# A change to a kernel

A Trainium2 kernel in Tile. Each change is traced through the code before it is run; then its result is given, and at the end why.

## The inputs

From the reference program:

~~~python
D_MODEL = 1024
BATCH = 1
SEQ = 2048
DEPTH = 2
GRID_W = 64
CTX_LEN = 256
HEAD_DIM = 64
MIX_WIDTH = D_MODEL
GROUP_WIDTH = MIX_WIDTH // 2
N_Q_HEADS = GROUP_WIDTH // HEAD_DIM
N_KV_HEADS = N_Q_HEADS // 4
KV_WIDTH = N_KV_HEADS * HEAD_DIM
HYENA_WIDTH = GROUP_WIDTH
HYENA_ORDER = 2
HYENA_SHORT_CONV = 3
HYENA_EMB = 33
HYENA_HIDDEN = 64
HYENA_DECAY_TARGET = 1e-2
HYENA_SHORT_DECAY_PCT = 0.3
HYENA_LONG_DECAY_PCT = 1.5
Q_BLOCK = 128
WINDOW = 128
NA_ROWS = 8
NA_COLS = 16
ROPE_THETA = 10000.0
EPS = 1e-6
NEG_INF = -1e30
N_EVEN = (DEPTH + 1) // 2
N_ODD = DEPTH // 2
EVEN_SPLITS = (GROUP_WIDTH, KV_WIDTH, KV_WIDTH, (HYENA_ORDER + 1) * HYENA_WIDTH, GROUP_WIDTH, HYENA_WIDTH)
ODD_SPLITS = (GROUP_WIDTH, KV_WIDTH, KV_WIDTH, GROUP_WIDTH, GROUP_WIDTH, GROUP_WIDTH, GROUP_WIDTH, GROUP_WIDTH)
IN_WIDTH = sum(EVEN_SPLITS)
kernel_name = "hybrid_flow_backbone"
_drawn_inputs = setup_inputs
def setup_inputs(seed: int = 0) -> dict:
    key = jax.random.key(seed)
    keys = iter(jax.random.split(key, 32))
    def nrm(shape, std):
        return std * jax.random.normal(next(keys), shape, jnp.float32)
    n_filter_out = HYENA_ORDER * 2 * HYENA_WIDTH
    n_hy_in = (HYENA_ORDER + 1) * HYENA_WIDTH
    return {
        'x': nrm((BATCH, SEQ, D_MODEL), 1.0),
        'c': nrm((BATCH, D_MODEL), 1.0),
        'ctx': nrm((BATCH, CTX_LEN, D_MODEL), 1.0),
        'c_ctx': nrm((D_MODEL,), 1.0),
        'norm_g': 1.0 + nrm((DEPTH, D_MODEL), 0.1),
        'w_ada': nrm((DEPTH, D_MODEL, 3 * D_MODEL), D_MODEL ** -0.5),
        'b_ada': nrm((DEPTH, 3 * D_MODEL), 0.01),
        'w_in': nrm((DEPTH, D_MODEL, IN_WIDTH), D_MODEL ** -0.5),
        'w_out': nrm((DEPTH, MIX_WIDTH, D_MODEL), MIX_WIDTH ** -0.5),
        'glob_q_norm': 1.0 + nrm((N_EVEN, HEAD_DIM), 0.1),
        'glob_k_norm': 1.0 + nrm((N_EVEN, HEAD_DIM), 0.1),
        'hy_conv_w': nrm((N_EVEN, HYENA_SHORT_CONV, n_hy_in), HYENA_SHORT_CONV ** -0.5),
        'hy_conv_b': nrm((N_EVEN, n_hy_in), 0.01),
        'hy_w1': nrm((N_EVEN, HYENA_EMB, HYENA_HIDDEN), HYENA_EMB ** -0.5),
        'hy_b1': nrm((N_EVEN, HYENA_HIDDEN), 0.01),
        'hy_w2': nrm((N_EVEN, HYENA_HIDDEN, HYENA_HIDDEN), HYENA_HIDDEN ** -0.5),
        'hy_b2': nrm((N_EVEN, HYENA_HIDDEN), 0.01),
        'hy_freq': 1.0 + nrm((N_EVEN, HYENA_HIDDEN), 0.1),
        'hy_w3': nrm((N_EVEN, HYENA_HIDDEN, n_filter_out), HYENA_HIDDEN ** -0.5),
        'hy_skip': nrm((N_EVEN, HYENA_ORDER, HYENA_WIDTH), 0.5),
        'win_q_norm': 1.0 + nrm((N_ODD, HEAD_DIM), 0.1),
        'win_k_norm': 1.0 + nrm((N_ODD, HEAD_DIM), 0.1),
        'win_sink': nrm((N_ODD, N_Q_HEADS), 0.5),
        'nat_q_norm': 1.0 + nrm((N_ODD, HEAD_DIM), 0.1),
        'nat_k_norm': 1.0 + nrm((N_ODD, HEAD_DIM), 0.1),
        'nat_rpb': nrm((N_ODD, N_Q_HEADS, 2 * NA_ROWS - 1, 2 * NA_COLS - 1), 0.1),
    }
def setup_inputs(seed=0):
    import zlib
    import numpy as np
    out = dict(_drawn_inputs(seed))
    spreads = {}
    factors = {'ctx': 8.0,
     'glob_q_norm': 8.0,
     'glob_k_norm': 8.0,
     'win_q_norm': 8.0,
     'win_k_norm': 21.414,
     'win_sink': 8.0,
     'nat_q_norm': 8.0,
     'nat_k_norm': 8.0,
     'nat_rpb': 200.0}
    for name, (base, spread) in spreads.items():
        noise = np.random.default_rng([zlib.crc32(name.encode()), seed]).standard_normal(out[name].shape)
        drawn = base * np.exp(spread * noise) if base else spread * noise
        out[name] = jnp.asarray(drawn.astype(out[name].dtype))
    for name, factor in factors.items():
        out[name] = (out[name] * factor).astype(out[name].dtype)
    return out
~~~

## The kernel

This version passes the check below. Parts that the changes do not touch are left out, as marked.

~~~python
import math
from contextlib import ExitStack
import numpy as np
import concourse.bass as bass
from concourse import mybir
from concourse.masks import make_identity
F32 = mybir.dt.float32
BF16 = mybir.dt.bfloat16
F32R = mybir.dt.float32r
AF = mybir.ActivationFunctionType
ALU = mybir.AluOpType
AX = mybir.AxisListType
PSUM = bass.MemoryType.PSUM
DRAM = bass.MemoryType.DRAM
P = 128
# ... lines 16 to 29 left out
def kern(ctx, tc, nc, I, C, out):
    cp = ctx.enter_context(tc.tile_pool(name="cp", bufs=1))
    dr = ctx.enter_context(tc.tile_pool(name="dr", bufs=1, space=DRAM))
    V, S, G, T = nc.vector, nc.scalar, nc.gpsimd, nc.tensor
    ident = cp.tile([P, P], F32, tag="ident", name="ident")
    make_identity(nc, ident)
    ones = cp.tile([P, P], F32, tag="ones", name="ones")
# ... lines 37 to 47 left out
    S.activation(th, cc, AF.Tanh, scale=0.5)
    V.scalar_tensor_tensor(out=th, in0=th, scalar=1.0, in1=cc, op0=ALU.add, op1=ALU.mult)
    for j in range(2):
        V.tensor_scalar(out=sil[:, :, j], in0=th[:, j, :], scalar1=0.5, scalar2=None, op0=ALU.mult)
# ... lines 52 to 67 left out
        for kt in range(8):
# ... lines 69 to 75 left out
        pt = ps.tile([P, 4, P], F32, tag=tags[0], name=f"adat_{layer}", bufs=tags[1])
# ... lines 77 to 88 left out
    def rsqrt(sb, y, v, w, tag, bufs=2):
# ... lines 90 to 92 left out
        V.tensor_tensor(out=t, in0=v, in1=y, op=ALU.mult)
        V.tensor_tensor(out=t, in0=t, in1=y, op=ALU.mult)
        V.tensor_scalar(out=t, in0=t, scalar1=-0.5, scalar2=1.5, op0=ALU.mult, op1=ALU.add)
        V.tensor_tensor(out=y, in0=y, in1=t, op=ALU.mult)
    def cmul(sb, Y, pX, pH, real0, nb=2):
        lo, hi = slice(0, 64), slice(64, P)
        X = sb.tile([P, 512], F32, tag="cmX", name="cmX", bufs=nb)
        A = sb.tile([P, 512], F32, tag="cmt", name="cmt", bufs=nb)
        S.copy(A, pX)
        S.copy(X[lo], pX[hi])
        S.copy(X[hi], pX[lo])
        V.tensor_tensor(out=A, in0=pH, in1=A, op=ALU.mult)
        V.tensor_tensor(out=X, in0=pH, in1=X, op=ALU.mult)
        V.tensor_tensor(out=Y[lo], in0=A[lo], in1=A[hi], op=ALU.subtract)
        V.tensor_tensor(out=Y[hi], in0=X[lo], in1=X[hi], op=ALU.add)
        if real0:
            V.tensor_copy(Y[0:1], A[0:1])
            V.tensor_copy(Y[64:65], A[64:65])
    fA = dr.tile([2, 64, 64, 512], F32, tag="fA", name="fA")
# ... lines 112 to 114 left out
    v0 = dr.tile([18, P, P], F32, tag="v0", name="v0")
# ... lines 116 to 118 left out
    zD = dr.tile([16, P, 512], F32, tag="zD", name="zD")
    XA = dr.tile([2, 64, 64, 512], F32, tag="XA", name="XA")
    XC = dr.tile([2, 32, 2, 64, 512], F32, tag="XC", name="XC")
# ... lines 122 to 134 left out
        V.tensor_reduce(out=ss[:, :nh], in_=sq[:, :n].rearrange("p (h d) -> p h d", d=64), axis=AX.X, op=ALU.add)
        V.tensor_scalar(out=ss[:, :nh], in0=ss[:, :nh], scalar1=1.0 / 64, scalar2=EPS, op0=ALU.mult, op1=ALU.add)
# ... lines 137 to 141 left out
        V.tensor_tensor(out=x3, in0=p3, in1=rs[:, :nh].unsqueeze(2).to_broadcast([P, nh, 64]), op=ALU.mult)
# ... lines 143 to 157 left out
        pt = pst.tile([P, 4, P], F32, tag="pt", name=f"pt{tt}", bufs=npt)
# ... lines 159 to 167 left out
        for kt in range(8):
# ... lines 169 to 172 left out
    rings = []
# ... lines 174 to 180 left out
        for kt in range(0, 8, m):
# ... lines 182 to 209 left out
        def gain(self, nm, sc=1.0):
# ... lines 211 to 235 left out
                pt = self.ps.tile([P, 4, P], F32, tag="pt", name="lnpt", bufs=self.npt)
# ... lines 237 to 275 left out
            def f(ps, tt):
                vt = self.rg.tile([P, 512], F32, tag="bo", name="vt", bufs=3)
                S.copy(vt, ps)
                nc.sync.dma_start(dst[tt], vt)
# ... lines 280 to 282 left out
            def f(ps, tt):
                qk_evac(self.sb, self.ps, ps[:, 0:128], 2, tt, dk[:, :, tt * P:(tt + 1) * P], (self.rp, gr), self.npt, self.r0)
                vt = self.sb.tile([P, P], F32, tag="vt", name="vt", bufs=2)
                S.copy(vt, ps[:, 128:256])
                nc.sync.dma_start(dv[tt], vt)
            return f
    def finish_y(sb, y, ft, t0, n, yT=yT, tags=("yhi", "ylo"), bufs=2, eng=None):
        hi = sb.tile([P, 512], F32R, tag=tags[0], name="yhi", bufs=bufs)
        lo = sb.tile([P, 512], F32R, tag=tags[1], name="ylo", bufs=bufs)
        S.copy(hi[:, :n], y)
        (eng or V).tensor_tensor(out=lo[:, :n], in0=y, in1=hi[:, :n].bitcast(F32), op=ALU.subtract)
        nc.sync.dma_start(yT[0, ft, :, t0:t0 + n], hi[:, :n].bitcast(F32))
        nc.sync.dma_start(yT[1, ft, :, t0:t0 + n], lo[:, :n].bitcast(F32))
    half = [slice(0, 64), slice(64, P)]
# ... lines 297 to 302 left out
        return sb.tile([P, 512], F32, tag="s", name=nm, bufs=SC)
# ... lines 304 to 306 left out
        V.tensor_scalar(out=a, in0=ps, scalar1=b, scalar2=fr, op0=ALU.add, op1=ALU.mult)
        V.tensor_scalar(out=k, in0=a, scalar1=1.0 / PI2, scalar2=MAGIC, op0=ALU.mult, op1=ALU.add)
        V.tensor_scalar(out=k, in0=k, scalar1=MAGIC, scalar2=None, op0=ALU.subtract)
        for c in (PIA, PIB):
            V.scalar_tensor_tensor(out=a, in0=k, scalar=-c, in1=a, op0=ALU.mult, op1=ALU.add)
        V.tensor_scalar(out=a, in0=a, scalar1=3.1415925, scalar2=-3.1415925, op0=ALU.min, op1=ALU.max)
# ... lines 313 to 315 left out
    def filter_loads(sb, ztiles):
        zf, ld = {}, []
        D = dict(zf=zf)
        def add(nm, t, *pairs):
            D[nm] = t
            ld.extend((lambda d=d, x=x: nc.sync.dma_start(d, x)) for d, x in pairs)
# ... lines 322 to 350 left out
        ld.append(lambda t=t: nc.sync.dma_start(t, C['dftAf']))
        return D, ld
    rc = [cp.tile([P, 2, 4], F32, tag=f"rc{i}", name=f"rc{i}") for i in range(2)]
    def filters(sb, ps, D):
        zf, w1, pc, w2, dl, dscc, w3, dsc, dA = (D[k] for k in ("zf", "w1", "pc", "w2", "dl", "dscc", "w3", "dsc", "dA"))
# ... lines 356 to 386 left out
        def taps(nq, mm, dcol, behind, ctxt):
# ... lines 388 to 390 left out
            for q in list(range(1, nq)) + [0]:
                dec = scr(sb, "dec")
                S.activation(dec, dl, AF.Exp, scale=dcol[:, q:q + 1])
                for o in range(2):
# ... lines 395 to 408 left out
                    if wait:
                        wait.pop()()
                    if q:
                        wait.append(late)
            if wait:
                wait.pop()()
# ... lines 415 to 450 left out
        def stage_a(o, q, st):
            pA = ps.tile([P, 512], F32, tag="x", name="pA", bufs=3)
            for i, (x, y) in enumerate(three):
                T.matmul(pA, (dAh, dAl)[x], st[y], start=(i == 0), stop=(i == 2))
            ev = scr(sb, "fev")
            cnt[0] += 1
            if cnt[0] % 2:
                V.tensor_copy(ev, pA)
            else:
                S.copy(ev, pA)
            nc.sync.dma_start(fA[o, 2 * q:2 * q + 2].rearrange("j c d -> (j c) d"), ev)
# ... lines 462 to 473 left out
        V.tensor_scalar(out=w[:, 8:12, :], in0=w[:, 8:12, :], scalar1=0.5, scalar2=None, op0=ALU.mult)
# ... lines 475 to 480 left out
        V.scalar_tensor_tensor(out=prm, in0=nat(u[:, 0:n]), scalar=w[:, k, 0:1], in1=prm, op0=ALU.mult, op1=ALU.add)
        V.scalar_tensor_tensor(out=prm, in0=nat(u[:, 2:n + 2]), scalar=w[:, k, 2:3], in1=prm, op0=ALU.mult, op1=ALU.add)
    def quarters(dst, even, odd):
        V.tensor_tensor(out=dst[:, 0], in0=even[:, 0], in1=even[:, 1], op=ALU.add)
        V.tensor_tensor(out=dst[:, 1], in0=even[:, 0], in1=even[:, 1], op=ALU.subtract)
        return [[dst[:, 0]], [dst[:, 1]], [odd[:, 0], odd[:, 1]], [odd[:, 0], odd[:, 1]]]
    def ctx_hyena(sb, ps):
        w = conv_weights(1)
        zc = sb.tile([P, 3, 2, 512], F32, tag="zc", name="zc")
        for part in range(3):
# ... lines 491 to 496 left out
            for t in range(2):
                pt = ps.tile([P, 4, P], F32, tag="x", name="ptc", bufs=3)
# ... lines 499 to 502 left out
        for o in range(2):
            Y = sb.tile([P, 4, 512], F32, tag="Yc", name="Yc", bufs=1)
# ... lines 505 to 510 left out
            hs, xs = quarters(tpc[:, 2:4], even, odd), quarters(sb.tile([P, 2, 512], F32, tag="te", name="xe", bufs=1), src, src)
            for m in range(4):
                dF = sb.tile([P, 2, P], F32, tag="dF", name="dF", bufs=2)
                nc.sync.dma_start(dF, C['dftF'][:, :, m * P:(m + 1) * P])
                pX = ps.tile([P, 512], F32, tag="x", name="pX", bufs=3)
                for kt, x in enumerate(xs[m]):
                    T.matmul(pX, dF[:, kt, :], x, start=(kt == 0), stop=(kt == len(xs[m]) - 1))
                pH = ps.tile([P, 512], F32, tag="x", name="pH", bufs=3)
# ... lines 519 to 521 left out
            zn = zc[:, 0]
# ... lines 523 to 530 left out
        for ct in range(4):
            pt = ps.tile([P, 4, P], F32, tag="x", name="pty", bufs=3)
            for t in range(2):
                T.transpose(pt[:, t, :], src[:, t, ct * P:(ct + 1) * P], ident)
            gt = sb.tile([P, 256], F32, tag="ucx", name="gt", bufs=2)
            nc.sync.dma_start(gt, g0[4 + ct, :, 2048:2304])
            y = sb.tile([P, 256], F32, tag="ucc", name="yc", bufs=5)
            V.tensor_tensor(out=y, in0=pt.rearrange("p a b -> p (a b)")[:, :256], in1=gt, op=ALU.mult)
            finish_y(sb, y, 4 + ct, 2048, 256, tags=("cmX", "cmt"), bufs=1)
    def first_stage(sb):
        dA = sb.tile([P, P], F32, tag="dA", name="dA")
        nc.sync.dma_start(dA, C['dftA'])
        hi = sb.tile([P, P], F32R, tag="dAh", name="dAh")
        lo = sb.tile([P, P], F32R, tag="dAl", name="dAl")
        S.copy(hi, dA)
        V.tensor_tensor(out=lo, in0=dA, in1=hi.bitcast(F32), op=ALU.subtract)
# ... lines 547 to 555 stand in the diff
        w = convw[0] = conv_weights(0)
        dA = first_stage(sb)[0]
        for part, ch in [(p, h) for p in range(2) for h in range(2)]:
            ucs = []
            for ct in (2 * ch, 2 * ch + 1):
                k = part * 4 + ct
                uc = sb.tile([P, 64, 32], F32, tag="uc", name="uc", bufs=4)
# ... lines 563 to 577 left out
            for g in range(0, 16, 2):
                if part == 0:
                    pt = pool2.tile([P, 2, 256], F32, tag="pt", name="ptz", bufs=2)
                else:
                    pt = ps.tile([P, 2, 256], F32, tag="x", name="ptz", bufs=3)
                for i in range(2):
                    for j in range(2):
                        T.transpose(pt[:, i, P * j:P * j + P], ucs[j][:, (g + i) * P:(g + i + 1) * P], ident)
                if part == 1:
                    if g % 4 == 0:
                        zt = etile().rearrange("p (g c) -> p g c", c=256)
                    S.copy(zt[:, g % 4:g % 4 + 2, :], pt)
                    if g % 4:
                        nc.sync.dma_start(zD[g - 2:g + 2, :, cs].rearrange("g p c -> p g c"), zt)
                    continue
                zt = [ztile(g // 2 % 2).rearrange("p (g c) -> p g c", c=256) for _ in range(2)]
                stack(zt, pt)
                ev = etile().rearrange("p (h g c) -> p h g c", h=2, c=256)
                for h in range(2):
                    pA = ps.tile([P, 2, 256], F32, tag="x", name="hpA", bufs=3)
# ... lines 598 to 635 stand in the diff
            for j in (0, 2):
                if j == 0:
                    V.scalar_tensor_tensor(out=y, in0=u[:, j:j + 512], scalar=w[:, k, j:j + 1], in1=y, op0=ALU.mult, op1=ALU.add)
                else:
                    t = sb.tile([P, 512], F32, tag="hzn", name="hx2", bufs=2)
# ... lines 641 to 695 stand in the diff
        def load_k(h):
            G.memset(K2[h][64:65].bitcast(F32), 1.0)
            for s in range(2):
                nc.sync.dma_start(K1[h][64 * s:64 * s + 64].bitcast(F32), qk0[8 + h, 0:64, :])
            nc.sync.dma_start(K2[h][0:64].bitcast(F32), qk0[8 + h, 64:128, :])
        CH = [(c, min(512, 2304 - c)) for c in range(0, 2304, 512)]
        def load_q(qb, hp):
            q1 = sb.tile([P, 2, 512], F32R, tag="Q1", name="Q1", bufs=3)
            q2 = sb.tile([65, 2, 512], F32R, tag="Q2", name="Q2", bufs=3)
            src = qk0[2 * hp:2 * hp + 2, :, qb * 512:qb * 512 + 512].rearrange("h p t -> p h t")
            nc.sync.dma_start(q1.bitcast(F32), src)
            nc.sync.dma_start(q2[0:64].bitcast(F32), src[0:64])
            mx = sb.tile([P, 8, 5], F32, tag="mx", name="mx", bufs=3)
            return q1, q2, mx
        def max_unit(hp, q, i):
            q1, q2, mx = q
# ... lines 712 to 806 stand in the diff
            if i + 1 < n:
                units[i + 1][0]()
            if 0 <= i < n:
                if units[i][1] is not None:
                    units[i][1]()
            if 0 <= i - 2 < n and units[i - 2][2] is not None:
                units[i - 2][2]()
    def gqa(A, load_q, k1, k2, vt, blocks, vblocks, mask, sink, G_, Y_):
        c0 = min(b[0] for b in blocks)
        nk = sum(b[2] for b in blocks)
        D = {}
        def scores(u):
            if u == 0:
                D["q"] = load_q()
                D["p"] = [A.p([P, 4, nk]) for _ in range(2)]
                D["den"] = A.sb.tile([P, 8], F32, tag="gden", name="gden", bufs=3)
                D["mx"] = A.sb.tile([P, 8], F32, tag="gmx", name="gmx", bufs=2)
            q1, q2 = D["q"]
            mx, den = D["mx"], D["den"]
# ... lines 826 to 848 left out
        def values():
            po = A.o("go")
            nv = len(vblocks)
            for i, kt in enumerate(vblocks):
                pT = []
                for kv in range(2):
                    pt = A.t("gpt")
                    for g in range(4):
                        T.transpose(pt[:, g, :], D["p"][kv][:, g, i * P:(i + 1) * P], ident)
                    t = A.pT("gpT")
                    (V.tensor_copy if kv and i % 2 == 0 else S.copy)(t, pt)
                    pT.append(t)
                for kv in range(2):
                    T.matmul(po[64 * kv:64 * kv + 64], vt[:, kt, kv * 64:kv * 64 + 64], pT[kv], start=(i == 0), stop=(i == nv - 1))
            D["po"] = po
            attn_norm(A, D)
# ... lines 865 to 874 left out
        gt = A.gt("ggt")
        for sl, g, _ in parts:
# ... lines 877 to 881 left out
        V.scalar_tensor_tensor(out=gt, in0=pr, scalar=0.5, in1=gt, op0=ALU.mult, op1=ALU.mult)
        y = D["o"]
        G.tensor_tensor(out=y, in0=y, in1=gt, op=ALU.mult)
        hi, lo = A.hl("ahi", F32R), A.hl("alo", F32R)
        S.copy(hi, y)
        G.tensor_tensor(out=lo, in0=y, in1=hi.bitcast(F32), op=ALU.subtract)
        for sl, _, st in parts:
# ... lines 889 to 892 left out
    def ctx_attn(sb, ps):
        q1 = sb.tile([P, 8, 256], F32R, tag="q1", name="cq1")
        nc.sync.dma_start(q1.bitcast(F32), qk0[0:8, :, 2048:2304].rearrange("h p t -> p h t"))
        q2 = sb.tile([P, 4, 256], F32R, tag="q2", name="cq2")
        k1 = sb.tile([P, 2, 256], F32R, tag="k1", name="ck1")
        k2 = sb.tile([P, 256], F32R, tag="k2", name="ck2")
# ... lines 899 to 903 left out
        vt = sb.tile([P, 2, P], F32, tag="v", name="cv")
        nc.sync.dma_start(vt, v0[16:18].rearrange("t p d -> p t d"))
        A = K()
        A.sb = sb
# ... lines 908 to 913 left out
        units = []
# ... lines 915 to 924 left out
    L, Rt = dict(side="left"), dict(side="right")
    stW, stS, stG, stH = ExitStack(), ExitStack(), ExitStack(), ExitStack()
# ... lines 927 to 929 left out
    with stS as st:
        sb = st.enter_context(tc.tile_pool(name="s0", bufs=1, **L))
        ps = st.enter_context(tc.tile_pool(name="s0p", bufs=1, space=PSUM, **L))
# ... lines 933 to 943 left out
        def ln0(g, xs=None):
# ... lines 945 to 1028 left out
        with ExitStack() as s2:
            fs = s2.enter_context(tc.tile_pool(name="lc", bufs=1))
            latent_conv(fs, xp, ps, lambda i: (sb, fs)[i].tile([P, 512], F32R, tag="lnh", name="zst", bufs=2),
                        lambda: sb.tile([P, 1024], F32, tag="lnx", name="zev", bufs=6))
        gates((0,))
        kvq()
    HB = 2
    hy = stH.enter_context(tc.tile_pool(name="hy", bufs=1, **L))
    hyp = stH.enter_context(tc.tile_pool(name="hyp", bufs=1, space=PSUM, **L))
    gates((1,))
# ... lines 1039 to 1062 stand in the diff
        for cd, t0, n, off in GRP[g]:
            tiles += [(16 if cd else t0 // P) + i for i in range(n // P)]
        def rows(t, tt):
# ... lines 1066 to 1071 stand in the diff
            if g == 0 and i == 0:
                gate_half(gl[:, c], mm("pg"), 0, 0, b)
            ty = [xo.tile([P, 8, P], F32R, tag=f"oy{s}", name=f"oy{s}", bufs=2) for s in range(2)]
            for s in range(2):
                nc.sync.dma_start(ty[s].bitcast(F32), yT[s, :, :, tt * P:(tt + 1) * P].rearrange("f p t -> p f t"))
            gate = gl[:, c]
            if tt == 16:
                w_out["gc"] = rg.tile([P, 512], F32, tag="bo", name="gc", bufs=3)
# ... lines 1080 to 1082 left out
            if xs is None:
                x = rg.tile([P, 512], F32, tag="bo", name="oh", bufs=3)
                nc.sync.dma_start(x, rows(I['x'][0], tt)[:, c])
            else:
                if len(xs) == i:
                    xt = xo.tile([P, 1024], F32, tag="lnx", name="ox", bufs=6)
# ... lines 1089 to 1096 left out
            po = mm("pso")
# ... lines 1098 to 1104 left out
    def residual(g, xs):
        i = 0
        for b in GRP[g]:
            nt = b[2] // P
            Proj.stats(pl, b, xs[i:i + nt])
            i += nt
    def window_keys():
        wm = aw.tile([P, 1152], F32, tag="wm", name="wm")
        nc.sync.dma_start(wm, C['wmask'])
        sk = aw.tile([P, 8], F32, tag="sk", name="sk")
        nc.sync.dma_start(sk, bcast_rows(I['win_sink'][0], P))
        V.tensor_scalar(out=sk, in0=sk, scalar1=-1.0, scalar2=None, op0=ALU.mult)
        wk1 = aw.tile([P, 2, 2304], F32R, tag="wk1", name="wk1")
        wk2 = aw.tile([P, 2304], F32R, tag="wk2", name="wk2")
        wvt = aw.tile([P, 18, P], F32, tag="wv", name="wv")
        for s in range(2):
            r = slice(64 * s, 64 * s + 64)
            nc.sync.dma_start(wk1[r].bitcast(F32), qk1[8:10, 0:64].rearrange("h p t -> p h t"))
# ... lines 1123 to 1137 stand in the diff
    mms = [(rgp, "pa", 1), (rgp, "pb", 1)]
    hT1 = stT.enter_context(tc.tile_pool(name="hT1", bufs=1, **Rt))
    ps = stT.enter_context(tc.tile_pool(name="ips1", bufs=1, space=PSUM, **Rt))
    s1 = stC.enter_context(tc.tile_pool(name="s1", bufs=1, **Rt))
    mms.append((ps, "mm", 3))
    pj = Proj(1, rg, hT1, s1, xo, ps, 3, mms)
    pj.mm = mm1
    rings.append((hT1, "x", 3))
    for g in range(3):
        if g:
            xs = []
            w_out.clear()
            for j in out_jobs(g, (0,) if g == 1 else (0, 1), xs, (1,) if g == 1 else ()):
                j(mm1)
            residual(g, xs)
# ... lines 1153 to 1155 left out
        if g == 2:
            stX.close()
            aw = stA.enter_context(tc.tile_pool(name="aw", bufs=1, **L))
# ... lines 1159 to 1170 left out
    with ExitStack() as st:
        sb = st.enter_context(tc.tile_pool(name="at1", bufs=1, **Rt))
        ps = st.enter_context(tc.tile_pool(name="ats1", bufs=1, space=PSUM, **Rt))
        A = K()
        A.sb = sb
# ... lines 1176 to 1191 left out
        A.pT, A.pN, A.ao, A.gt, A.hl, A.q2 = small("whia", 4), small("wloa", 4), small("bo", 3), small("wraw", WR), small("whib", 4), small("wlob", 4)
        def window(qt):
            tok = slice(qt * P, qt * P + P)
            def load_q():
                q1 = aw.tile([P, 8, P], F32R, tag="wq1", name="wq1", bufs=2)
                nc.sync.dma_start(q1.bitcast(F32), qk1[0:8, :, tok].rearrange("h p t -> p h t"))
                q2 = A.q2("wq2", F32R)
                for s in range(2):
                    nc.sync.dma_start(q2[64 * s:64 * s + 64].bitcast(F32), qk1[4 * s:4 * s + 4, 0:64, tok].rearrange("h p t -> p h t"))
                return q1, q2
# ... lines 1202 to 1206 left out
        nm = sb.tile([P, 23 * 64], F32, tag="nm", name="nmask")
# ... lines 1208 to 1234 left out
        def nat_block(hp, qb):
            D = {}
# ... lines 1237 to 1287 left out
            def values(j):
                if j == 0:
                    D["po"] = A.o("no")
                po, kts, vt = D["po"], D[2 * j][1], heads[hp][3]
                for i0 in range(0, len(kts), 4):
                    ks = kts[i0:i0 + 4]
                    full = [i for i, (c, n, kt) in enumerate(ks) if n == P]
                    a, b = full[0], full[-1] + 1
                    pTs = []
                    for h in range(2):
                        p = D[2 * j + h][0]
                        pt = A.t("npt")
                        pT = A.pN("npT")
                        for i, (c, n, kt) in enumerate(ks):
                            T.transpose(pt[:n, i, :], p[:, c:c + n], ident)
                        (V.tensor_copy if h == 1 else S.copy)(pT[:, a:b, :], pt[:, a:b, :])
                        for i, (c, n, kt) in enumerate(ks):
                            if n < P:
                                V.tensor_copy(pT[0:64, i, :], pt[0:64, i, :])
                        pTs.append(pT)
                    for i, (c, n, kt) in enumerate(ks):
                        for h in range(2):
                            T.matmul(po[64 * h:64 * h + 64, j, :], vt[:n, kt, 64 * h:64 * h + 64], pTs[h][:n, i, :],
                                     start=(i0 + i == 0), stop=(i0 + i == len(kts) - 1), skip_group_check=True)
                if j == 3:
                    attn_norm(A, D)
# ... lines 1314 to 1318 left out
        def out_pool():
            stA.close()
            return stO.enter_context(tc.tile_pool(name="op1", bufs=1, **L))
        O = {}
        def prepare():
            O["sb"] = op = out_pool()
            O["gl"] = op.tile([P, 1024], F32, tag="gl", name="gl")
# ... lines 1326 to 1330 left out
        units = []
# ... lines 1332 to 1368 left out
def make_consts():
# ... lines 1370 to 1403 left out
    A = np.zeros((2, 2, 32, 2, 64))
# ... lines 1405 to 1444 left out
    D = np.zeros((2, 64, 2, 32))
# ... lines 1446 to 1472 left out
    I = np.zeros((4, 2, 64, 256))
# ... lines 1474 to 1483 left out
def kernel(**inputs):
# ... lines 1485 to 1489 left out
    for name in _INS:
        a = np.ascontiguousarray(inputs[name])
        arrays[f"in_{name}_dram"] = a
        I[name] = nc.dram_tensor(f"in_{name}_dram", a.shape, mybir.dt.from_np(a.dtype), kind="ExternalInput").ap()
# ... lines 1494 to 1501 left out
~~~

## The check

Each version is built for the chip and then run in the instruction-level simulator with its race detector on. The run must end, and the outputs must be finite and agree with the reference within bounds. A version can fail by a data race, a semaphore race, a deadlock, NaN or inf, wrong values, a read of memory that it has not written, or a refusal by the build. The simulator fills memory that was never written with NaN and refuses most reads of bytes that still belong to an earlier tile. Tile gives a tile its slot at its first write; tiles of one tag take their slots in the order in which the code first writes them, while other ready work may be reordered; a deadlock over slots is found when the kernel is built.

## Change 1, to the kernel above

~~~diff
--- before.py
+++ after.py
@@ -547,9 +547,10 @@
         def f(ps, z, h):
             T.matmul(ps, hi, z[h], start=True, stop=False)
             T.matmul(ps, lo[half[h]], z[h][half[h]], start=False, stop=True)
-        def f2(ps, z, h):
+        def f2(pss, z):
             for i, (x, y) in enumerate(((0, 0), (0, 1), (1, 0))):
-                T.matmul(ps, (hi, lo)[x][half[h]], z[y][half[h]], start=(i == 0), stop=(i == 2))
+                for h in range(2):
+                    T.matmul(pss[h], (hi, lo)[x][half[h]], z[y][half[h]], start=(i == 0), stop=(i == 2))
         return f, f2
     convw = [None]
     def latent_conv(sb, ps, pool2, ztile, etile):
@@ -598,38 +599,35 @@
                     dA(pA, zt, h)
                     (S.copy if h else V.tensor_copy)(ev[:, h], pA)
                     nc.sync.dma_start(XA[0].rearrange("(g h j) r d -> h (j r) g d", h=2, j=2)[h, :, g:g + 2, cs], ev[:, h])
-    def hyena_long(sb, ps):
+    def hyena_steps(sb, ps):
         dA = first_stage(sb)[1]
         dD = sb.tile([P, 64], F32, tag="hdD", name="hdD")
         nc.sync.dma_start(dD, C['dftD'])
+        yb = sb.tile([P, 4, 2048], F32, tag="yb", name="yb")
+        D = {}
+        def bank(nm):
+            return ps.tile([P, 512], F32, tag="h", name=nm, bufs=HB)
         def stage_a(o, g, z):
             zt = [sb.tile([P, 512], F32R, tag="hst", name="hst", bufs=2) for _ in range(2)]
             S.copy(zt[0], z)
             V.tensor_tensor(out=zt[1], in0=z, in1=zt[0].bitcast(F32), op=ALU.subtract)
+            pA = [bank("hpA") for _ in range(2)]
+            dA(pA, zt)
             for h in range(2):
-                pA = ps.tile([P, 512], F32, tag="h", name="hpA", bufs=HB)
-                dA(pA, zt, h)
-                ev = sb.tile([P, 512], F32, tag="hev", name="hev", bufs=3)
-                S.copy(ev, pA)
+                ev = sb.tile([P, 512], F32, tag="hev", name="hev", bufs=2)
+                S.copy(ev, pA[h])
                 n2 = 4 * g + 2 * h
                 nc.sync.dma_start(XA[o, n2:n2 + 2].rearrange("j c d -> (j c) d"), ev)
-        yb = sb.tile([P, 4, 2048], F32, tag="yb", name="yb")
-        def inv(o, k2, dc, Y):
-            pC = ps.tile([P, 512], F32, tag="h", name="hpC", bufs=HB)
-            T.matmul(pC, dc, Y, start=True, stop=True)
-            ev = sb.tile([P, 512], F32, tag="hev", name="hevc", bufs=3)
-            S.copy(ev, pC)
-            nc.sync.dma_start(XC[o, k2].rearrange("r n c -> (r n) c"), ev)
         def last_gate(ct, b):
             w, k, t0 = convw[0], 8 + ct, 512 * b
-            u = sb.tile([P, 514], F32, tag="hdi", name="hu", bufs=2)
+            u = sb.tile([P, 514], F32, tag="hdi", name="hu", bufs=4)
             lo, hi = max(t0 - 1, 0), min(t0 + 513, 2048)
             if b == 0:
                 G.memset(u[:, 0:1], 0.0)
             if b == 3:
                 G.memset(u[:, 513:514], 0.0)
             nc.sync.dma_start(u[:, lo - t0 + 1:hi - t0 + 1], u0[k, :, lo:hi])
-            gt = sb.tile([P, 512], F32, tag="hz", name="hgt", bufs=3)
+            gt = sb.tile([P, 512], F32, tag="hz", name="hgt", bufs=2)
             nc.sync.dma_start(gt, g0[4 + ct, :, t0:t0 + 512])
             y = yb[:, ct, t0:t0 + 512]
             S.activation(y, u[:, 1:513], AF.Identity, bias=w[:, k, 3:4], scale=w[:, k, 1:2])
@@ -641,55 +639,84 @@
                     S.activation(t, u[:, j:j + 512], AF.Copy, scale=w[:, k, j:j + 1])
                     G.tensor_tensor(out=y, in0=y, in1=t, op=ALU.add)
             G.tensor_tensor(out=y, in0=y, in1=gt, op=ALU.mult)
+        def load_k(o, k2):
+            if k2 % 4 == 0:
+                D["dB", o, k2 // 4] = dB = sb.tile([P, 4, P], F32, tag="hdB", name="hdB", bufs=2)
+                nc.sync.dma_start(dB, C['dftB'][:, k2:k2 + 4, :])
+                D["dC", o, k2 // 4] = dC = sb.tile([P, 4, P], F32, tag="hdC", name="hdC", bufs=2)
+                nc.sync.dma_start(dC, C['dftC'][:, k2:k2 + 4, :])
+            xb = sb.tile([P, 512], F32, tag="hxb", name="hxb", bufs=3)
+            nc.sync.dma_start(xb, XA[o, :, 2 * k2:2 * k2 + 2, :].rearrange("n r c -> r n c"))
+            fb = sb.tile([P, 512], F32, tag="hfb", name="hfb", bufs=3)
+            nc.sync.dma_start(fb, fA[o, :, 2 * k2:2 * k2 + 2, :].rearrange("n r c -> r n c"))
+            D["in", o, k2] = xb, fb
+        def inv(o, k2):
+            pC = bank("hpC")
+            T.matmul(pC, D["dC", o, k2 // 4][:, k2 % 4, :], D.pop(("Y", o, k2)), start=True, stop=True)
+            ev = sb.tile([P, 512], F32, tag="hev", name="hevc", bufs=2)
+            S.copy(ev, pC)
+            nc.sync.dma_start(XC[o, k2].rearrange("r n c -> (r n) c"), ev)
+        def forward(o, k2):
+            xb, fb = D.pop(("in", o, k2))
+            dB = D["dB", o, k2 // 4][:, k2 % 4, :]
+            pX = bank("hpX")
+            T.matmul(pX, dB, xb, start=True, stop=True)
+            pH = bank("hpH")
+            T.matmul(pH, dB, fb, start=True, stop=True)
+            D["Y", o, k2] = Y = sb.tile([P, 512], F32, tag="hY", name="hY", bufs=2)
+            cmul(sb, Y, pX, pH, k2 == 0, 1)
+            if o == 0 and k2 % 2:
+                last_gate(*divmod(k2 // 2, 4))
+        def load_g(o, g):
+            if o == 0:
+                xt = sb.tile([P, 512], F32, tag="hz", name="hx", bufs=2)
+                nc.sync.dma_start(xt, zD[g])
+                D["xt", g] = xt
+            dis = []
+            for h in range(2):
+                n2 = 4 * g + 2 * h
+                di = sb.tile([P, 514], F32, tag="hdi", name="hdi", bufs=4)[:, :512]
+                nc.sync.dma_start(di, XC[o, :, :, n2:n2 + 2, :].rearrange("k r n c -> n (k r) c"))
+                dis.append(di)
+            D["di", o, g] = dis
+        def last(o, g):
+            D["pD", o, g] = pD = bank("hpD")
+            for h, di in enumerate(D.pop(("di", o, g))):
+                T.matmul(pD[64 * h:64 * h + 64, :], dD, di, start=True, stop=True)
+            zn = sb.tile([P, 512], F32, tag="hzn", name="hzn", bufs=2)
+            if o == 0:
+                V.tensor_tensor(out=zn, in0=pD, in1=D.pop(("xt", g)), op=ALU.mult)
+            else:
+                (S.copy if g % 2 else V.tensor_copy)(zn, pD)
+            D["zn", o, g] = zn
+        def after(o, g):
+            zn = D.pop(("zn", o, g))
+            if o == 0:
+                stage_a(1, g, zn)
+            else:
+                pt = ps.tile([P, 4, P], F32, tag="h", name="hpt", bufs=HB)
+                for ct in range(4):
+                    T.transpose(pt[:, ct, :], zn[:, ct * P:(ct + 1) * P], ident)
+                yv = yb.rearrange("p c (n g j) -> p g c j n", g=16, j=4)[:, g]
+                V.tensor_tensor(out=yv, in0=pt.rearrange("p c (j n) -> p c j n", j=4), in1=yv, op=ALU.mult)
+        def finish():
+            for ct in range(4):
+                for b in range(4):
+                    finish_y(sb, yb[:, ct, b * 512:b * 512 + 512], 4 + ct, b * 512, 512, tags=("hev", "hev"), bufs=2, eng=(G, V)[(b + ct) % 2])
+        steps = []
         for o in range(2):
-            late = None
             for k2 in range(32):
-                if o == 0 and k2 % 2:
-                    last_gate(*divmod(k2 // 2, 4))
-                if k2 % 4 == 0:
-                    dB = sb.tile([P, 4, P], F32, tag="hdB", name="hdB", bufs=2)
-                    nc.sync.dma_start(dB, C['dftB'][:, k2:k2 + 4, :])
-                    dC = sb.tile([P, 4, P], F32, tag="hdC", name="hdC", bufs=2)
-                    nc.sync.dma_start(dC, C['dftC'][:, k2:k2 + 4, :])
-                xb = sb.tile([P, 512], F32, tag="hxb", name="hxb", bufs=2)
-                nc.sync.dma_start(xb, XA[o, :, 2 * k2:2 * k2 + 2, :].rearrange("n r c -> r n c"))
-                fb = sb.tile([P, 512], F32, tag="hfb", name="hfb", bufs=2)
-                nc.sync.dma_start(fb, fA[o, :, 2 * k2:2 * k2 + 2, :].rearrange("n r c -> r n c"))
-                pX = ps.tile([P, 512], F32, tag="h", name="hpX", bufs=HB)
-                T.matmul(pX, dB[:, k2 % 4, :], xb, start=True, stop=True)
-                pH = ps.tile([P, 512], F32, tag="h", name="hpH", bufs=HB)
-                T.matmul(pH, dB[:, k2 % 4, :], fb, start=True, stop=True)
-                Y = sb.tile([P, 512], F32, tag="hY", name="hY", bufs=2)
-                cmul(sb, Y, pX, pH, k2 == 0)
-                if late is not None:
-                    inv(o, *late)
-                late = (k2, dC[:, k2 % 4, :], Y)
-            inv(o, *late)
+                early = [] if k2 == 0 else [lambda o=o, k2=k2: inv(o, k2 - 1)]
+                steps.append([[lambda o=o, k2=k2: load_k(o, k2)], early + [lambda o=o, k2=k2: forward(o, k2)], []])
+            steps.append([[], [lambda o=o: inv(o, 31)], []])
+            steps += [[[], [], []], [[], [], []]]
             for g in range(16):
-                if o == 0:
-                    xt = sb.tile([P, 512], F32, tag="hz", name="hx", bufs=3)
-                    nc.sync.dma_start(xt, zD[g])
-                pD = ps.tile([P, 512], F32, tag="h", name="hpD", bufs=HB)
-                for h in range(2):
-                    n2 = 4 * g + 2 * h
-                    di = sb.tile([P, 514], F32, tag="hdi", name="hdi", bufs=2)[:, :512]
-                    nc.sync.dma_start(di, XC[o, :, :, n2:n2 + 2, :].rearrange("k r n c -> n (k r) c"))
-                    T.matmul(pD[64 * h:64 * h + 64, :], dD, di, start=True, stop=True)
-                zn = sb.tile([P, 512], F32, tag="hzn", name="hzn", bufs=2)
-                if o == 0:
-                    V.tensor_tensor(out=zn, in0=pD, in1=xt, op=ALU.mult)
-                    stage_a(1, g, zn)
-                else:
-                    (S.copy if g % 2 else V.tensor_copy)(zn, pD)
-                    pt = ps.tile([P, 4, P], F32, tag="h", name="hpt", bufs=HB)
-                    for ct in range(4):
-                        T.transpose(pt[:, ct, :], zn[:, ct * P:(ct + 1) * P], ident)
-                    yv = yb.rearrange("p c (n g j) -> p g c j n", g=16, j=4)[:, g]
-                    V.tensor_tensor(out=yv, in0=pt.rearrange("p c (j n) -> p c j n", j=4), in1=yv, op=ALU.mult)
-        for ct in range(4):
-            for b in range(4):
-                finish_y(sb, yb[:, ct, b * 512:b * 512 + 512], 4 + ct, b * 512, 512, tags=("hev", "hev"), bufs=3, eng=(G, V)[(b + ct) % 2])
-    def glob_attn(sb, ps, ps2, fill):
+                early = [] if g == 0 else [lambda o=o, g=g: after(o, g - 1)]
+                steps.append([[lambda o=o, g=g: load_g(o, g)], early, [lambda o=o, g=g: last(o, g)]])
+            steps.append([[], [lambda o=o: after(o, 15)], []])
+            steps += [[[], [finish], []]] if o else [[[], [], []], [[], [], []]]
+        return steps
+    def glob_attn(sb, ps, hooks):
         K1 = [sb.tile([P, 2304], F32R, tag=f"K1{h}", name="K1") for h in range(2)]
         K2 = [sb.tile([65, 2304], F32R, tag=f"K2{h}", name="K2") for h in range(2)]
         vt = sb.tile([P, 18, P], F32, tag="V", name="V")
@@ -712,95 +739,119 @@
             u, c = divmod(i, 5)
             h, qt = divmod(u, 4)
             c0, n = CH[c]
-            pm = ps.tile([P, 512], F32, tag="m", name="pm", bufs=3)
+            pm = ps.tile([P, 512], F32, tag="m", name="pm", bufs=2)
             T.matmul(pm[:, :n], q1[:, h, qt * P:(qt + 1) * P], K1[hp // 2][:, c0:c0 + n], start=True, stop=True)
             V.tensor_reduce(out=mx[:, u, c:c + 1], in_=pm[:, :n], axis=AX.X, op=ALU.max)
         def max_fin(q):
             q1, q2, mx = q
             nm = sb.tile([P, 8], F32, tag="nm", name="nm", bufs=2)
             V.tensor_reduce(out=nm, in_=mx, axis=AX.X, op=ALU.max, negate=True)
-            pm = ps.tile([P, 512], F32, tag="m", name="pmt", bufs=3)
+            pm = ps.tile([P, 512], F32, tag="m", name="pmt", bufs=2)
             T.transpose(pm[0:8, 0:P], nm, ident)
             mr = sb.tile([8, P], F32R, tag="mr", name="mr", bufs=2)
             V.tensor_copy(mr, pm[0:8, 0:P])
             for h in range(2):
                 nc.sync.dma_start(q2[64:65, h, :].bitcast(F32), mr[4 * h:4 * h + 4, :].bitcast(F32))
-        def key_unit(n, hp, q, kt, po, acc):
-            q1, q2, mx = q
-            kv = hp // 2
-            p = sb.tile([P, 2, 512], F32, tag="Pt", name="Pt", bufs=3)
-            for h in range(2):
-                if n >= 12 and kt % 2:
-                    s = ps2.tile([P, 512], F32, tag="s2", name="pS", bufs=2)
-                else:
-                    s = ps.tile([P, 512], F32, tag="s", name="pS", bufs=2)
-                T.matmul(s, K1[kv][:, kt * P:(kt + 1) * P], q1[:, h, :], start=True, stop=False)
-                T.matmul(s, K2[kv][:, kt * P:(kt + 1) * P], q2[:, h, :], start=False, stop=True)
-                S.activation(p[:, h, :], s, AF.Exp)
-            for h in range(2):
-                T.matmul(po[64 * h:64 * h + 64, :], vt[:, kt, kv * 64:kv * 64 + 64], p[:, h, :], start=(kt == 0), stop=(kt == 17))
-            e = int(kt % 3 != 0)
+        units = [(qb, hp) for qb in range(4) for hp in range(4)]
+        qs = [load_q(*units[0])]
+        load_k(0)
+        steps = [0]
+        def max_step():
+            u, k = divmod(steps[0], 41)
+            if u >= 16:
+                return
+            steps[0] += 1
+            if k == 0 and u:
+                qs.append(load_q(*units[u]))
+            if k < 40:
+                max_unit(units[u][1], qs[u], k)
+            else:
+                max_fin(qs[u])
+            if u == 0 and k in (5, 10, 15):
+                t = (K1[1], K2[1][0:64], vt[:, 0, :])[k // 5 - 1]
+                V.tensor_copy(t[:, 0:1], qs[0][2][0:t.shape[0], k // 5 - 1, 0:1])
+                if k == 15:
+                    nc.sync.dma_start(vt, v0.rearrange("t p d -> p t d"))
+                    load_k(1)
+        def scores(n, kt, h, pt):
+            q1, q2, _ = qs[n]
+            kv = units[n][1] // 2
+            s = ps.tile([P, 512], F32, tag="s", name="pS", bufs=3)
+            T.matmul(s, K1[kv][:, kt * P:(kt + 1) * P], q1[:, h, :], start=True, stop=False)
+            T.matmul(s, K2[kv][:, kt * P:(kt + 1) * P], q2[:, h, :], start=False, stop=True)
+            S.activation(pt[:, h, :], s, AF.Exp)
+        def add(acc, kt, p):
+            e = int(kt % 6 != 0)
             if acc[e] is None:
                 acc[e] = sb.tile([P, 2, 512], F32, tag=f"pacc{e}", name=f"pacc{e}", bufs=1 + e)
                 (G if e else V).tensor_copy(acc[e], p)
             else:
                 (G if e else V).tensor_tensor(out=acc[e], in0=acc[e], in1=p, op=ALU.add)
-        def finish(n, unit, yo, acc):
-            qb, hp = unit
+            if kt == 17:
+                G.tensor_tensor(out=acc[1], in0=acc[0], in1=acc[1], op=ALU.add)
+        def values(n, kt, p, po):
+            kv = units[n][1] // 2
+            for h in range(2):
+                T.matmul(po[64 * h:64 * h + 64, :], vt[:, kt, kv * 64:kv * 64 + 64], p[:, h, :], start=(kt == 0), stop=(kt == 17))
+        def finish(n, yo, acc):
+            qb, hp = units[n]
             gt = sb.tile([P, 512], F32, tag="agt", name="agt", bufs=1)
             nc.sync.dma_start(gt, g0[hp, :, qb * 512:qb * 512 + 512])
-            pd = ps.tile([P, 512], F32, tag="s", name="pd", bufs=2) if n < 10 else ps2.tile([P, 512], F32, tag="s2", name="pd", bufs=2)
+            pd = ps.tile([P, 512], F32, tag="m", name="pd", bufs=2)
             for h in range(2):
-                for i, a in enumerate(acc):
-                    T.matmul(pd[64 * h:64 * h + 64, :], ones[:, 0:64], a[:, h, :], start=(i == 0), stop=(i == len(acc) - 1))
+                T.matmul(pd[64 * h:64 * h + 64, :], ones[:, 0:64], acc[:, h, :], start=True, stop=True)
             rec = sb.tile([P, 512], F32, tag="rec", name="rec", bufs=1)
             V.reciprocal(rec, pd)
             V.tensor_tensor(out=rec, in0=rec, in1=gt, op=ALU.mult)
-            y = sb.tile([P, 512], F32, tag="ya", name="ya", bufs=1)
-            V.scalar_tensor_tensor(out=y, in0=yo, scalar=0.5, in1=rec, op0=ALU.mult, op1=ALU.mult)
-            finish_y(sb, y, hp, qb * 512, 512)
-        units = [(qb, hp) for qb in range(4) for hp in range(4)]
-        qs = [load_q(*units[0])]
-        load_k(0)
-        done = [0, 0]
-        def load_rest():
-            for t in (K1[1], K2[1][0:64], vt[:, 0, :]):
-                V.tensor_copy(t[:, 0:1], qs[0][2][0:t.shape[0], done[1] // 5 - 1, 0:1])
-            nc.sync.dma_start(vt, v0.rearrange("t p d -> p t d"))
-            load_k(1)
-        def max_step():
-            u, k = done
-            if k == 0 and u:
-                qs.append(load_q(*units[u]))
-            max_unit(units[u][1], qs[u], k)
-            done[1] += 1
-            if u == 0 and done[1] == 5:
-                load_rest()
-            if done[1] == 40:
-                max_fin(qs[u])
-                done[:] = u + 1, 0
-        while done[0] < 1:
+            V.scalar_tensor_tensor(out=yo, in0=yo, scalar=0.5, in1=rec, op0=ALU.mult, op1=ALU.mult)
+            finish_y(sb, yo, hp, qb * 512, 512, bufs=1)
+        batches = [(n, kt) for n in range(16) for kt in range(0, 18, 2)]
+        nb = len(batches)
+        acc, po, ended, last = {}, {}, {}, None
+        total = 16 * 41
+        def upto(b, share):
+            due = min(total, int(41 + 14 + (b + share) * 41 / 9))
+            while steps[0] < due:
+                max_step()
+        while steps[0] < 41:
             max_step()
-        for n, (qb, hp) in enumerate(units):
-            q = qs[n]
-            po = ps.tile([P, 512], F32, tag="o", name="po", bufs=1)
-            acc = [None, None]
-            for kt in range(18):
-                key_unit(n, hp, q, kt, po, acc)
-                if n and kt == 1:
-                    finish(n, units[n - 1], *prev)
-                if (n, kt) in fill:
-                    fill[n, kt](lambda nm: ps.tile([P, 512], F32, tag="m", name=nm, bufs=3))
-                for _ in range(3):
-                    if done[0] < min(n + 3, 16):
-                        max_step()
-            yo = sb.tile([P, 512], F32, tag="yo", name="yo", bufs=1)
-            S.copy(yo, po)
-            if n < 15:
-                G.tensor_tensor(out=acc[1], in0=acc[0], in1=acc[1], op=ALU.add)
-                acc = acc[1:]
-            prev = (yo, acc)
-        finish(16, units[15], *prev)
+        for b in range(nb + 3):
+            first, early, late = hooks(b)
+            for f in first:
+                f()
+            ptiles = []
+            if b < nb:
+                n, kt = batches[b]
+                if kt == 0:
+                    acc[n] = [None, None]
+                for i in range(2):
+                    p = sb.tile([P, 2, 512], F32, tag="Pt", name="Pt", bufs=PB)
+                    ptiles.append(p)
+                    for h in range(2):
+                        scores(n, kt + i, h, p)
+                        upto(b, (2 * i + h + 1) / 4)
+                        if early:
+                            early.pop(0)()
+            for f in early:
+                f()
+            if last is not None:
+                m, ks, tiles = last
+                if ks == 0:
+                    po[m] = ps.tile([P, 512], F32, tag="o", name="po", bufs=1)
+                for i in range(2):
+                    values(m, ks + i, tiles[i], po[m])
+                if ks == 16:
+                    yo = sb.tile([P, 512], F32, tag="yo", name="yo", bufs=2)
+                    S.copy(yo, po.pop(m))
+                    ended[b + 2] = m, yo
+            if b in ended:
+                m, yo = ended.pop(b)
+                finish(m, yo, acc.pop(m)[1])
+            for f in late:
+                f()
+            for i, p in enumerate(ptiles):
+                add(acc[n], kt + i, p)
+            last = (n, kt, ptiles) if b < nb else None
     def run(units):
         n = len(units)
         for i in range(-1, n + 2):
@@ -1039,24 +1090,26 @@
     stW.close()
     ga = stG.enter_context(tc.tile_pool(name="ga", bufs=1, **Rt))
     gap = stG.enter_context(tc.tile_pool(name="gap", bufs=1, space=PSUM, **Rt))
-    hyena_long(hy, hyp)
-    stH.close()
+    hsteps = hyena_steps(hy, hyp)
     def gate_half(gr, pg, layer, cd, j):
         r = 32 * j + cd
         T.matmul(pg, ident[0:64, r:r + 1].to_broadcast([64, P]), modM[layer], start=True, stop=True)
         V.tensor_copy(gr, pg)
     stR, stX, stT, stC, stA = (ExitStack() for _ in range(5))
-    gap2 = stG.enter_context(tc.tile_pool(name="gap2", bufs=1, space=PSUM, **L))
-    rg = stR.enter_context(tc.tile_pool(name="rg", bufs=1, **L))
-    xo = stX.enter_context(tc.tile_pool(name="xo", bufs=1, **L))
-    rings[:] = [(rg, "a", 4), (rg, "b", 4)]
+    O0 = {}
+    def out_pools():
+        stH.close()
+        O0["ps"] = stG.enter_context(tc.tile_pool(name="gap2", bufs=1, space=PSUM, **L))
+        O0["rg"] = stR.enter_context(tc.tile_pool(name="rg", bufs=1, **L))
+        O0["xo"] = stX.enter_context(tc.tile_pool(name="xo", bufs=1, **L))
+        rings[:] = [(O0["rg"], "a", 4), (O0["rg"], "b", 4)]
+        O0["gl"] = O0["xo"].tile([P, 1024], F32, tag="gl", name="gl")
     cnt = [0]
     def mm1(nm):
         slots = [m for m in mms for _ in range(m[2])]
         cnt[0] += 1
         pool, tag, n = slots[cnt[0] % len(slots)]
         return pool.tile([P, 512], F32, tag=tag, name=nm, bufs=n)
-    gl = xo.tile([P, 1024], F32, tag="gl", name="gl")
     w_out = {}
     def out_jobs(g, halves, xs=None, early=()):
         tiles = []
@@ -1066,6 +1119,7 @@
             return t[tt * P:(tt + 1) * P, :]
         def job(b, i, tt, mm):
             c = slice(512 * b, 512 * b + 512)
+            rg, xo, gl = O0["rg"], O0["xo"], O0["gl"]
             if i == 0 and w_out.get("b") != b:
                 w_out["b"] = b
                 w_out["w"] = load_w(I['w_out'][0][:, c], 512)
@@ -1123,15 +1177,28 @@
             nc.sync.dma_start(wk2[r].bitcast(F32), qk1[8 + s, 64:P])
         nc.sync.dma_start(wvt, v1w.rearrange("t p d -> p t d"))
         return wm, sk, wk1, wk2, wvt
+    xs = []
+    jobs = out_jobs(0, (0, 1), xs) + out_jobs(1, (1,))
+    NH = len(hsteps)
+    def hooks(b):
+        if b < NH:
+            first = [f for s in (hsteps[:3] if b == 0 else hsteps[b + 2:b + 3]) for f in s[0]]
+            return first, hsteps[b][1], hsteps[b][2]
+        if b == NH:
+            out_pools()
+        elif b >= NH + 3 and jobs:
+            j = jobs.pop(0)
+            return [], [lambda: j(lambda nm: O0["ps"].tile([P, 512], F32, tag="s2", name=nm, bufs=2))], []
+        return [], [], []
+    HB, PB = 2, 4
+    with tc.manual_schedule(engines={mybir.EngineType.PE}):
+        glob_attn(ga, gap, hooks)
+    for j in jobs:
+        j(lambda nm: O0["ps"].tile([P, 512], F32, tag="s2", name=nm, bufs=2))
+    rg, xo = O0["rg"], O0["xo"]
     pl = K()
     pl.lp = xo
     pl.junk = xo, "lnj"
-    xs = []
-    jobs = out_jobs(0, (0, 1), xs) + out_jobs(1, (1,))
-    at = [(n, kt) for n in range(10, 13) for kt in (4, 13)] + [(13, 9), (14, 9), (14, 14), (15, 1), (15, 5), (15, 9), (15, 13)]
-    glob_attn(ga, gap, gap2, dict(zip(at, jobs)))
-    for j in jobs[len(at):]:
-        j(lambda nm: gap.tile([P, 512], F32, tag="s", name=nm, bufs=2))
     residual(0, xs)
     stG.close()
     rgp = stR.enter_context(tc.tile_pool(name="rgp", bufs=1, space=PSUM, **L))
~~~

### Trace

1. Hunks in order.
 - `f2` takes two PSUM tiles and interleaves the halves.
 - `hyena_long` becomes `hyena_steps`, returning `[first, early, late]` lists. Rings: hev 3→2, hdi 2→4, hz 3→2, hxb and hfb 2→3, cmX/cmt 1.
 - `glob_attn` takes `hooks` and batches two key tiles. Rings: m 3→2, s 2→3, Pt 3→`PB`=4, yo 1→2, yhi/ylo 2→1; ya is gone; acc0 takes `kt % 6 == 0`.
 - `out_pools` opens gap2, rg and xo after `stH.close()`; `job` reads them from `O0`.
 - `hooks` and `manual_schedule` for PE surround `glob_attn`; `pl` moves below it.

2. PSUM. `gap` holds m 2 + s 3 + o 1 = 6 banks (formerly 3+2+1) and `hyp` holds h 2. That makes 8 while both are open. gap2 (s2, 2) comes only after `stH.close()`, so 8 again.

3. SBUF. hy: hev −2048, hz −2048, hxb and hfb +4096, cmX/cmt −4096, hdi +2 tiles of 2056 bytes. Net about +16 bytes, or 64 with padding to 32. ga: Pt +4096, yo +2048, ya −2048, yhi/ylo −4096, net 0. hy and ga were open together before as well. The total cannot be formed from the printed lines, but the growth is tens of bytes.

4. `f2`: each `pss[h]` gets three matmuls, `start=(i == 0)`, on row tiles 0 and 64. Could row tiles collide, or one `start` clear the other group's bits? `pA = [bank("hpA") for _ in range(2)]` gives two banks, and the Trainium skill's PSUM page makes clearing and collision matters of one bank × quadrant. `latent_conv` takes `first_stage(sb)[0]`, whose form is unaltered. No other printed caller of `f2` exists.

5. Step indices. Per o: 32 forward steps, inv 31, two blanks, 16 g steps, `after(15)`, then two blanks (o=0) or `finish` (o=1). o=0 spans 0..53, o=1 spans 54..106, so `NH` = 107. `hooks(0)` runs the loads of steps 0-2; `hooks(b)` those of b+2.

6. Are loads moved ahead of their DRAM writers? `load_g(0,0)` is step 35, run at b=33; `inv(0,31)` is traced at b=32. `load_k(1,0)` is step 54, run at b=52; `after(0,15)`, which writes the last of `XA[1]`, is traced at 51. `load_g(1,0)` is step 89, run at 87; `inv(1,31)` is at 86. Every read follows its write in program order, so Tile orders the pair.

7. Rings of the forward half. hxb: load 3 at b=1 needs tile 0, freed by `forward(0,0)` at b=0. hdB/hdC: group 2 loads at b=6; group 0's last use is `inv(0,3)` at b=4. hY: two slots, Y(k) read by `inv` next step. Bank h: per step pC, pX, pH; pX wants the previous pH, which the previous `cmul` has read. PE order never precedes its own release.

8. Rings of the g half. `load_g(0,2)` runs in `first` at b=35, but its two hdi slots and its hz slot belong to g=0, whose readers are in `last(0,0)`, in `late` of that same b=35. Is this a slot cycle? The waiting instructions are DMAs on sync, not in the PE-only manual order. The PE work before `last(0,0)` needs only scores, max units, values and di(0), loaded at b=33. The first consumer of the stalled tiles is `last(0,2)` at b=37. The stall therefore ends without a loop; it costs prefetch distance only. Each tag's first-write order agrees with code order.

9. `last` reads pD into zn at once, so `after` in the following step may take both h banks in `stage_a`. zn has two slots and lives one step. In `last`, the two halves write partitions 0-63 and 64-127, separate quadrants with separate groups.

10. Attention, max steps. 41 run first, then `due` = 55 + (b+share)·41/9. At b=9n at least 55+41n steps are done, more than 41(n+1), so `max_fin` has filled row 64 of q2 before unit n's scores. At the end of unit n, `due` = 96+41n, so `load_q(n+2)` may be out: units n, n+1, n+2 fit three slots, and unit n−1's scores are already traced. The cap is 656, and u at step 655 is 15, so the early `return` never spins the loop.

11. The touches at k = 5, 10, 15 read `mx[:, 0..2, 0:1]`, written by max units 0, 5 and 10. Each is written before its read. The full vt DMA and `load_k(1)` follow at k=15, inside the first 41 steps, before any `values` or unit 2.

12. Pt: batch b takes two of four slots, needing batch b−2 freed. Its adds are at the end of b−2 and its values at b−1, both earlier. s: three slots, each freed by the Exp. po: allocated at b=9n+1, copied at 9n+9, next at 9n+10. `ended` gives finish at 9n+11; for n=15 that is 146, the last trip of `range(147)`.

13. Denominators. kt 0, 6, 12 go to acc0, the others to acc1; at kt 17 acc0 is folded in after acc1's own add. pacc0 has one slot: the fold at the end of b=9n+8 precedes the next write at 9n+9. pacc1 has two; finish at 9n+11 precedes unit n+2 at 9n+18. `finish` multiplies `ones` with `acc[:, h, :]`, one complete group per quadrant pair. `yo` is updated in place element for element, which is legal.

14. Output jobs start at b=110. yT of units 0-7 is long traced, and unit 11's finish falls at b=110. Six lnx slots suggest six tiles per group, so group 1 starts about b=122 and stays within tokens below 1536; those units are all finished. `GRP` is left out, so this is not certain. `finish` of hyena at 106 precedes. Left pools close and open in the former order. s2 tiles: the gate copy and the po consumers are in the same job.

15. `pl` is now assigned after the jobs run. In the printed lines only `residual`, called later, uses it; lines 1080-1104 are partly unseen. `tc.manual_schedule` is not shown elsewhere either; its refusal cannot be argued from the code.

16. Weighing: no fault was found on the page. The riskiest new access is the hdi/hz prefetch under a fixed PE order, closed by `D["di", o, g]` being first consumed two steps later and the DMAs lying off PE. Residual risk: the unseen job lines and the manual scheduling itself. The forecast is a pass.

Verdict before the run: it passes the check (chance of passing: 81 in 100).

### Result

The version passed the check. It also gave the right result on a Trainium2 chip.

## Why change 1 passed

A near version produced NaN or inf:

~~~text
NonfiniteError: XC_87 has 2048 nan elements, 3.125%
~~~

From that version to this one:

~~~diff
--- before.py
+++ after.py
@@ -710,10 +710,10 @@
                 steps.append([[lambda o=o, k2=k2: load_k(o, k2)], early + [lambda o=o, k2=k2: forward(o, k2)], []])
             steps.append([[], [lambda o=o: inv(o, 31)], []])
-            steps.append([[], [], []])
+            steps += [[[], [], []], [[], [], []]]
             for g in range(16):
                 early = [] if g == 0 else [lambda o=o, g=g: after(o, g - 1)]
                 steps.append([[lambda o=o, g=g: load_g(o, g)], early, [lambda o=o, g=g: last(o, g)]])
             steps.append([[], [lambda o=o: after(o, 15)], []])
-            steps.append([[], [finish] if o else [], []])
+            steps += [[[], [finish], []]] if o else [[[], [], []], [[], [], []]]
         return steps
     def glob_attn(sb, ps, hooks):
~~~

The easiest place to break was the two-step load lead: `hooks(b)` takes `hsteps[b + 2:b + 3]` for the loads and runs them as `first`, before `hsteps[b][1]`. Tile makes a DRAM read wait only for writes traced before it. Each phase change therefore needs two blank steps after the step that does the last write.

Here `inv(0,31)` is step 32 and `load_g(0,0)` is step 35, so the load runs at b=33, one trip after the write.

The near version had a single blank. `load_g(0,0)` was step 34 and ran in `first` of b=32, before `inv(0,31)` in `early` of that trip. Its DMA reads `XC[o, :, :, n2:n2 + 2, :]`: 32·2·2·512 = 65536 elements, of which k2=31 supplies 2048. The message gives exactly that, `2048 nan elements, 3.125%`, or 1/32.

By the same count the near version ran `load_k(1,0)` (step 52) at b=50, before `after(0,15)` wrote the last of `XA[1]`. No run shows that second one, because the NaN in XC came first. The two pairs of blanks close both.

The rule comes from the code's trace order; the message confirms it.

The trace in hindsight. The forecast was right, and step 6 decided it: it placed `load_g(0,0)` at b=33 after `inv(0,31)` at 32, `load_k(1,0)` at 52 after 51, and `load_g(1,0)` at 87 after 86, all of which recount correctly.

Step 10 is false at both ends: "At b=9n at least 55+41n steps are done, more than 41(n+1)". Before the first scores at b=0 exactly 41 are done, not 55; `max_fin(0)` is the 41st, so row 64 is still filled. At b=135, n=15, the cap leaves 656 done, not 670, which equals 41·16; `max_fin(15)` is the 656th, so row 64 is filled there too.

Step 14 guessed the six tiles per group with `GRP` left out. Step 15 left open `tc.manual_schedule` and the unseen job lines. The pass settles that the build accepts them and that the PE order has no slot cycle.

To carry over. When loads are hoisted a fixed number of steps ahead and run first in each trip, count at every phase boundary whether the load through DRAM is still traced after the last write it reads; a lead of two, with the write in the later part of a trip, needs two blank steps.
